# A change to a kernel

A Trainium2 kernel in raw Bass. Each change is traced through the code before it is run; then its result is given, and at the end why.

## The inputs

From the reference program:

~~~python
D_MODEL = 1024
BATCH = 1
SEQ = 1024
DEPTH = 2
D_MIX = D_MODEL
DN_HEADS = 4
DN_DK = 128
DN_DV = 128
DN_CONV = 4
DN_CHUNK = 64
DN_WIDTH = DN_HEADS * DN_DV
DN_KEY_WIDTH = DN_HEADS * DN_DK
GLA_HEADS = 4
GLA_DK = 64
GLA_DV = 128
GLA_GATE_RANK = 16
GLA_TAU = 16.0
GLA_CHUNK = 16
GLA_WIDTH = GLA_HEADS * GLA_DV
GLA_KEY_WIDTH = GLA_HEADS * GLA_DK
IN_SIZES = (DN_KEY_WIDTH, DN_KEY_WIDTH, DN_WIDTH,
            DN_WIDTH,
            DN_HEADS, DN_HEADS,
            GLA_KEY_WIDTH, GLA_KEY_WIDTH, GLA_WIDTH,
            GLA_WIDTH,
            GLA_GATE_RANK)
D_IN_PROJ = 3 * 512 + 512 + 4 + 4 + 256 + 256 + 512 + 512 + 16
DEEPNORM_ALPHA = (2.0 * DEPTH) ** 0.25
DEEPNORM_BETA = (8.0 * DEPTH) ** -0.25
NORM_EPS = 1e-6
GRID_W = 64
N_HEADS = 16
HEAD_DIM = D_MODEL // N_HEADS
NA_ROWS = 8
NA_COLS = 16
NA_QCOLS = NA_COLS
NA_KCOLS = 2 * NA_COLS
GQA_KV_HEADS = 4
GQA_GROUP = N_HEADS // GQA_KV_HEADS
Q_BLOCK = 128
ROPE_THETA = 10000.0
N_GROUPS = 4
TOP_K = 2
def setup_inputs(seed=0):
    out = dict(first_inputs(seed))
    for name, value in second_inputs(seed + 1).items():
        if name != "x":
            out[name + "_2"] = value
    return out
def setup_inputs(seed=0):
    import zlib
    import numpy as np
    out = dict(_drawn_inputs(seed))
    spreads = {}
    factors = {'gla_gate_b': 3.873,
     'dn_norm_g': 7.421,
     'gla_norm_g': 6.919,
     'ada_b_2': 4.082,
     'na_rpb_2': 8.0,
     'gqa_q_norm_2': 33.707,
     'gqa_k_norm_2': 28.215,
     'moe_b_group_2': 8.0,
     'moe_b_expert_2': 6.409}
    for name, (base, spread) in spreads.items():
        noise = np.random.default_rng([zlib.crc32(name.encode()), seed]).standard_normal(out[name].shape)
        drawn = base * np.exp(spread * noise) if base else spread * noise
        out[name] = __import__('jax').numpy.asarray(drawn.astype(out[name].dtype))
    for name, factor in factors.items():
        out[name] = (out[name] * factor).astype(out[name].dtype)
    return out
~~~

## The kernel

This version passes the check below. Parts that the changes do not touch are left out, as marked.

~~~python
import itertools
import numpy as np
import concourse.bass as bass
from concourse import mybir
F32 = mybir.dt.float32
I32 = mybir.dt.int32
ALU = mybir.AluOpType
ACT = mybir.ActivationFunctionType
AX = mybir.AxisListType
P = 128
SEQ = 1024
D = 1024
NT = SEQ // P
NK = D // P
HALF = 512
DEPTH = 2
ALPHA = (2.0 * DEPTH) ** 0.25
NEG = -1e30
NA_ROWS, NA_COLS, NA_KEY_ROWS, NA_KEY_COLS = 8, 16, 12, 32
NA_KEYS = NA_KEY_ROWS * NA_KEY_COLS
DN_HEADS, GLA_HEADS, DN_DK, GLA_DK, GLA_DV, RANK = 4, 4, 128, 64, 128, 16
# ... lines 22 to 60 left out
    for n, first in enumerate((np.maximum(column - 8, 0), column, np.minimum(column + 8, 16))):
        t[:, K_COLS + n * NA_KEY_COLS:K_COLS + (n + 1) * NA_KEY_COLS] = np.where((key >= first) & (key < first + 16), 0, NEG)
    key = i[:, :NA_KEY_ROWS]
    for n, first in enumerate((np.maximum(row - 4, 0), np.minimum(row, 4))):
# ... lines 65 to 75 left out
class Steps:
    def __init__(self, engine, semaphore):
        self.engine, self.semaphore, self.count = engine, semaphore, 0
    def settle(self, instruction):
        self.count += 1
        instruction.then_inc(self.semaphore, 1)
        self.engine.wait_ge(self.semaphore, self.count)
# ... lines 83 to 93 left out
    m.ps = nc.alloc_psum_tensor("ps", [P, 8, HALF], F32)
    m.const = sb("const", [P, K_WIDTH])
    m.x_tok = sb("x_tok", [P, NT, D])
    m.xT = sb("xT", [P, NK, SEQ])
    m.mixT = sb("mixT", [P, NK, SEQ])
    m.work = sb("work", [P, 20 * SEQ])
# ... lines 100 to 114 left out
def more_memory(nc, m):
# ... lines 116 to 121 left out
    m.x_dram = nc.dram_tensor("scratch_x", [SEQ, D], F32, kind="Internal").ap()
    m.one, m.eps6, m.eps5 = sb("one", [P, 1]), sb("eps6", [P, 1]), sb("eps5", [P, 1])
# ... lines 124 to 128 left out
    m.mods = nc.dram_tensor("scratch_mods", [DEPTH, 6 * D], F32, kind="Internal").ap()
# ... lines 130 to 132 left out
    m.index = sb("index", [P, QUARTERS], I32)
# ... lines 134 to 136 left out
    m.spare = sb("spare", [P, 3 * HALF + 2 * HD + 512])
# ... lines 138 to 150 left out
MOD_PAIRS = (0, 1, 2, 3, 4, 6)
BEGUN_OUT, BEGUN_TILES = 6, 4
# ... lines 153 to 158 left out
        for name, bank in DELTA_PIECES if kind == DELTA else GATED_PIECES:
# ... lines 160 to 162 left out
def advance(work, n):
    for _ in range(n):
        next(work, None)
# ... lines 166 to 169 left out
def halves(ap):
    return [ap[:, half * HALF:(half + 1) * HALF] for half in range(2)]
# ... lines 172 to 187 left out
    b.X, b.XT, b.BT, b.T1 = unit[15], unit[16], unit[17:19], unit[19]
    b.wT, b.u, b.vn = b.BT[0], b.T1, b.X
    b.raw, b.kT, b.qT, b.vT = unit[20:23], unit[23], unit[24], unit[25]
# ... lines 191 to 211 left out
    b.S, b.rT = m.state, m.rows[64:64 + RANK, :]
# ... lines 213 to 222 left out
def hybrid_stage(nc, m, l, a):
# ... lines 224 to 241 left out
    x_back, z_silued, c_ready, upper_ready = (s[f"signal_{n}"] for n in range(71, 75))
# ... lines 243 to 257 left out
        bank, n = place[job, name]
# ... lines 259 to 261 left out
        bank, n = place[job, name]
# ... lines 263 to 267 left out
    with nc.Block() as block:
        @block.sync
        def _(sp):
# ... lines 271 to 327 left out
            for job, kind in enumerate(JOBS[1:], 1):
                before = job - 1
                pairs = iter(range(len(MOD_PAIRS) * (job - 2), len(MOD_PAIRS) * (job - 1)) if job >= 2 else ())
# ... lines 331 to 366 left out
        def _(pe):
# ... lines 368 to 506 left out
            def norm_sums(job):
                first = norms_before[job]
# ... lines 509 to 675 left out
            first = prologue(0)
# ... lines 677 to 697 left out
        def _(act):
# ... lines 699 to 791 left out
            def norm_roots(job):
                first = norms_before[job]
# ... lines 794 to 901 left out
            first = prologue(0)
# ... lines 903 to 911 left out
        def _(pool):
            st = Steps(pool, s["pool_step"])
# ... lines 914 to 966 left out
        def _(dve):
            st = Steps(dve, s["dve_step"])
# ... lines 969 to 1043 left out
            def mix(job):
                first, g = norms_before[job], job - DN_HEADS
# ... lines 1046 to 1057 left out
            def modulate(j, slot):
# ... lines 1059 to 1070 left out
            def delta_body(j, work):
# ... lines 1072 to 1095 left out
                for c in range(NT):
                    at = slice(c * P, (c + 1) * P)
                    dve.wait_ge(ws_ready, NT * j + c + 1)
                    dve.tensor_tensor(b.vn[:, at], b.u[:, at], m.ps[:, 2, c % 2 * P:(c % 2 + 1) * P],
                                      ALU.subtract).then_inc(vn_ready, 1)
# ... lines 1101 to 1109 left out
            def gated_body(j, work):
# ... lines 1111 to 1113 left out
                def exponent(n):
                    size = 2 * LEVELS[n]
                    blocks = B.rearrange("p (b n) -> p b n", n=size)
# ... lines 1117 to 1145 left out
                for i in range(n_levels + 1):
# ... lines 1147 to 1154 left out
                    if i == 4:
                        dve.tensor_tensor(chunks(b.k_dec), chunks(B)[:, :, P - 1:P].to_broadcast([P, NT, P]), chunks(B),
                                          ALU.subtract).then_inc(kd_diff, 1)
# ... lines 1158 to 1176 left out
            for n, (t, g) in enumerate(groups):
                if n % 2 == 0:
                    dve.wait_ge(turned_x, n + 1)
                    dve.tensor_copy(m.xT[:, 4 * g:4 * g + 4, t * P:(t + 1) * P], chunks(m.ps[:, n % 6, :])).then_inc(
# ... lines 1181 to 1203 left out
            first = prologue(0)
# ... lines 1205 to 1219 left out
    for dst, src in rows:
        sp.dma_start(dst, src.partition_broadcast(P)).then_inc(semaphore, 16)
def load_out_weights(sp, m, w_out, semaphore):
    for k in range(0, NK, 2):
        sp.dma_start(m.xT[:, k:k + 2, :], w_out[k * P:(k + 2) * P, :].rearrange("(k p) n -> p k n", p=P)).then_inc(
            semaphore, 16)
def out_stage(nc, m, ln_g, ln_b, eps, gate=None, modulate=None, x_store=None, background=None, begun=0):
# ... lines 1227 to 1236 left out
    with nc.Block() as block:
        @block.sync
        def _(sp):
            if gate is not None:
                load_rows(sp, [(gate_row, gate)], gate_loaded)
            load_rows(sp, [(g_row, ln_g), (b_row, ln_b)], rows_loaded)
            if modulate is not None:
                load_rows(sp, [(scale_row, modulate[1]), (shift_row, modulate[0])], shift_loaded)
            if background is not None:
                background(sp)
        @block.tensor
        def _(pe):
            def turn(n):
                pe.wait_ge(h_done if modulate is not None else x_done, n + 1)
                if n:
                    pe.wait_ge(copied, 2 * n)
                src = h[n % 3] if modulate is not None else m.x_tok[:, order[n], :]
                for half in range(2):
                    for k in range(4):
                        last = pe.transpose(m.ps[:, 6 + half, k * P:(k + 1) * P],
                                            src[:, (4 * half + k) * P:(4 * half + k + 1) * P], ident(m))
                    last.then_inc(turned, 1)
            for n, t in enumerate(order):
                if n >= 3:
                    pe.wait_ge(y_taken, n - 2)
                first = 0 if t == 0 else begun if t in part_of else 0
                for half in range(2):
                    for k in range(begun if t < BEGUN_TILES else 0, NK):
                        last = pe.matmul(m.ps[:, 2 * (n % 3) + half, :], m.mixT[:, k, t * P:(t + 1) * P],
                                         m.xT[:, k, half * HALF:(half + 1) * HALF],
                                         start=(k == first), stop=(k == NK - 1))
                last.then_inc(y_ready, 1)
                if n >= 2:
                    turn(n - 2)
            turn(NT - 2)
            turn(NT - 1)
        @block.scalar
        def _(act):
            def copy_out(n):
                t = order[n]
                for half in range(2):
                    act.wait_ge(turned, 2 * n + half + 1)
                    act.copy(m.mixT[:, 4 * half:4 * half + 4, t * P:(t + 1) * P],
                             chunks(m.ps[:, 6 + half, :])).then_inc(copied, 1)
            act.preload_act_table_set("natural_log_exp_and_others")
            for n, t in enumerate(order):
                root = m.cols[:, t:t + 1]
                act.wait_ge(var_ready, n + 1)
                act.activation(root, m.moments[:, t, 1:2], ACT.Ln, bias=eps[:]).then_inc(ln_ready, 1)
                act.wait_ge(ln_ready, n + 1)
                act.activation(root, root, ACT.Exp, scale=-0.5).then_inc(root_ready, 1)
                if n >= 2:
                    copy_out(n - 2)
                if x_store is not None:
                    act.wait_ge(x_done, n + 1)
                    act.dma_start(x_store[t * P:(t + 1) * P, :], m.x_tok[:, t, :]).then_inc(x_stored, 16)
            copy_out(NT - 2)
            copy_out(NT - 1)
            if x_store is not None:
                act.wait_ge(x_stored, 16 * NT)
        @block.vector
        def _(dve):
# ... lines 1299 to 1303 left out
            for n, t in enumerate(order):
# ... lines 1305 to 1327 left out
                dve.scalar_tensor_tensor(x, x, m.moments[:, t, 0:1], g_row, ALU.subtract, ALU.mult).then_inc(centred, 1)
# ... lines 1329 to 1341 left out
    m.xT, m.mixT = m.mixT, m.xT
HD = 64
GRID = 64
def relative_bias(sp, m, a):
# ... lines 1346 to 1351 left out
    zeros = m.work[0:NA_COLS, 14 * SEQ + HALF:14 * SEQ + HALF + 12 * NA_KEY_COLS]
    for first in (0, 244, 248, 252):
        sp.dma_start(m.bias_dram[:, first:first + 4, :, :].rearrange("c r t k -> c (r t k)"), zeros).then_inc(s["stored"], 16)
    with sp.Fori(0, NA_COLS) as i:
        for kind in range(3):
            dst = m.bias_dram[bass.ds((NA_COLS - 1) - i, 1), 4:244, kind, :]
            sp.dma_start(dst.rearrange("a (j p) k -> p (a j) k", p=120),
# ... lines 1359 to 1365 stand in the diff
BIAS_LOADS = 16 * NA_ROWS
MOVES = 16 * 16
OUT_BEGUN = ((0, 0, 6), (0, 1, 7), (1, 0, 2))
def neighbourhood_stage(nc, m, a):
    s = m.sem
    loaded = s["loaded_a"], s["loaded_b"], s["loaded_c"]
    bias_loaded, moved, masked = (s["loaded_d"], s["loaded_e"]), s["prefetched"], s["signal_0"]
# ... lines 1373 to 1379 stand in the diff
    at = [8 * SEQ]
    def take(n):
        at[0] += n
        assert at[0] <= 20 * SEQ
        return m.work[:, at[0] - n:at[0]]
    v_tiles = [take(16 * P).rearrange("p (g b n) -> p g b n", b=HALF_TILES, n=P) for _ in range(2)]
    bias = [take(6 * NA_KEYS).rearrange("p (h r n) -> p h r n", h=2, n=3 * NA_KEY_COLS) for _ in range(2)]
    prob = [[take(NA_KEYS) for _ in range(2)] for _ in range(2)]
    probT = take(2 * NA_KEYS).rearrange("p (h n) -> p h n", h=2)
# ... lines 1389 to 1394 stand in the diff
            def load_weights(j, pair):
                load_columns(sp, w[j], a["na_w_qkv_2"][0], pair * P + (2 - j) * D, P, loaded[j])
            def load_bias(u):
                pair, half = divmod(u, 2)
                for row in range(NA_ROWS):
                    first = 4 + pair * 30 + 7 - 4 * half - row
                    src = m.bias_dram[:, first:first + 30, :, :].rearrange("c (h r) t k -> c h (r t k)", h=2)
                    sp.dma_start(bias[u % 2][row * NA_COLS:(row + 1) * NA_COLS, :, :, :].rearrange("p h r n -> p h (r n)"),
                                 src[:, :, 0:3 * NA_KEYS]).then_inc(bias_loaded[u % 2], 16)
            def move_values(pair):
                tiles = v.rearrange("p (g e n) -> p e g n", e=2, n=P)
                for row in range(4):
                    for b, first in enumerate(NA_FIRST_KEY):
                        src = row % 2 * GRID + first
                        sp.dma_start(v_tiles[pair % 2][row * NA_KEY_COLS:(row + 1) * NA_KEY_COLS, :, b, :],
                                     tiles[src:src + NA_KEY_COLS, row // 2, :, :]).then_inc(moved, 16)
            for j in range(3):
                load_weights(j, 0)
            for pair in range(pairs):
                if pair:
                    sp.wait_ge(biased, 2 * NT * (pair - 1) + NT)
                load_bias(2 * pair)
                sp.wait_ge(projected, PIECES * pair + 2)
                if pair + 1 < pairs:
# ... lines 1419 to 1452 stand in the diff
                        for n in range(4 * NK):
                            t, k = 4 * j + n // NK, n % NK
                            last = pe.matmul(m.ps[:, bank, n // NK * P:(n // NK + 1) * P],
                                             m.xT[:, k, t * P:(t + 1) * P], w[0][:, k, :],
                                             start=(k == 0), stop=(k == NK - 1))
                            if n == 4 * NK - 1:
                                last.then_inc(projected, 1)
                            if n % 4 == 3:
                                yield
            def scores(i):
                pair, t = divmod(i, NT)
# ... lines 1464 to 1471 stand in the diff
                    last = pe.matmul(m.ps[:, head, 0:NA_KEYS].rearrange("p (r c) -> p r c", c=NA_KEY_COLS),
                                     q[pair % 2][d, t * P:(t + 1) * P],
                                     keys[:, 4 * half:4 * half + NA_KEY_ROWS,
                                          NA_FIRST_KEY[b]:NA_FIRST_KEY[b] + NA_KEY_COLS], start=True, stop=True)
                last.then_inc(scored, 1)
            def turn(i):
# ... lines 1478 to 1481 left out
                for head, done in enumerate((turned_a, turned_b)):
# ... lines 1483 to 1485 left out
                    last.then_inc(done, 1)
            def weigh(i):
                pair, t = divmod(i, NT)
                half, tile = divmod(t, HALF_TILES)
                blocks = NA_KEYS // P
# ... lines 1491 to 1502 left out
            def begin_out():
                pe.wait_ge(out_loaded, 16 * (NK // 2))
                for t, half, bank in OUT_BEGUN:
                    for k in range(pairs - 1):
                        pe.matmul(m.ps[:, bank, :], m.mixT[:, k, t * P:(t + 1) * P], m.xT[:, k, half * HALF:(half + 1) * HALF],
# ... lines 1508 to 1512 left out
            for i in range(count):
                pair, t = divmod(i, NT)
                if t == 0:
                    work = project(pair + 1) if pair + 1 < pairs else begin_out()
# ... lines 1517 to 1543 stand in the diff
                    p = prob[i % 2][head]
                    act.activation(p, p, ACT.Exp, bias=top[:, column(i, head)], scale=-1.0,
                                   accum_out=total[:, column(i, head)]).then_inc(exponent, 1)
            for piece in range(PIECES):
                evict(piece)
# ... lines 1549 to 1555 stand in the diff
                    for piece in range(done[0], done[1]):
                        evict(PIECES + piece)
                act.wait_ge(turned_a, i + 1)
                if i:
                    act.wait_ge(weighed, i)
                act.copy(probT[:, 0, :], m.ps[:, 3, 0:NA_KEYS]).then_inc(copied_a, 1)
# ... lines 1562 to 1570 stand in the diff
                tile = bias[u % 2][:, head, :, :]
                masks.settle(dve.scalar_tensor_tensor(tile, tile, -1.0, each_chunk(columns_of, NA_KEY_ROWS),
                                                      ALU.mult, ALU.subtract))
                masks.settle(dve.tensor_tensor(tile, tile, spread(rows, 3 * NA_KEY_COLS), ALU.subtract))
            def add_bias(i):
                pair, t = divmod(i, NT)
                half, b = divmod(t, HALF_TILES)
# ... lines 1578 to 1580 left out
                for head in range(2):
                    by_rows = [ap.rearrange("p (r c) -> p r c", c=NA_KEY_COLS) for ap in
                               (prob[i % 2][head], m.ps[:, head, 0:NA_KEYS])]
                    kind = slice(NA_KIND[b] * NA_KEY_COLS, (NA_KIND[b] + 1) * NA_KEY_COLS)
# ... lines 1585 to 1598 left out
            def finish(i):
                pair, t = divmod(i, NT)
                half, b = divmod(t, HALF_TILES)
                tokens = m.mixT[:, pair, half * HALF:(half + 1) * HALF].rearrange("p (r c) -> p r c", c=GRID)
                dve.wait_ge(weighed, i + 1)
                dve.tensor_copy(tokens[:, :, b * NA_COLS:(b + 1) * NA_COLS],
# ... lines 1605 to 1624 stand in the diff
ROPE_HALF = 16
def rope_table():
    t = np.arange(SEQ, dtype=np.int32)
    pos = np.stack([t // GRID, t % GRID], axis=-1).astype(np.float32)
# ... lines 1629 to 1635 left out
GQA_WIDE, GQA_BEGUN = (GROUP + 2) * HD, NT // 2
def first_bank(piece):
# ... lines 1638 to 1667 left out
def load_group_weights(sp, weights, w, g, semaphores):
    for (dst, col, n), semaphore in zip(((slice(0, 4 * HD), g * 4 * HD, 4 * HD),
                                         (slice(4 * HD, 5 * HD), g * HD + D, HD),
                                         (slice(5 * HD, 6 * HD), g * HD + (D + KV_HEADS * HD), HD)), semaphores):
        load_columns(sp, w[:, :, dst], weights, col, n, semaphore)
def grouped_query_stage(nc, m, a):
    s = m.sem
    loaded, tables = s["loaded_a"], s["loaded_b"]
# ... lines 1676 to 1694 left out
    with nc.Block() as block:
        @block.sync
        def _(sp):
            sp.dma_start(gain_q, a["gqa_q_norm_2"][0].partition_broadcast(P)).then_inc(tables, 16)
            sp.dma_start(gain_k, a["gqa_k_norm_2"][0].partition_broadcast(P)).then_inc(tables, 16)
            sp.dma_start(rope, a["rope"].rearrange("(t p) n -> p t n", p=P)).then_inc(tables, 16)
            for g in range(1, KV_HEADS):
                sp.wait_ge(projected, GQA_PIECES * (g - 1) + NT - GQA_BEGUN)
                load_group_weights(sp, a["gqa_w_qkv_2"][0], w, g, (loaded,) * 3)
            sp.wait_ge(projected, GQA_PIECES * (KV_HEADS - 1) + NT - GQA_BEGUN)
            load_out_weights(sp, m, a["gqa_w_o_2"][0], s["stored"])
            sp.wait_ge(s["stored"], 16 * (NK // 2))
        @block.tensor
        def _(pe):
            def project(g):
                for n in range(GQA_PIECES):
                    piece = piece_number(g, n)
# ... lines 1712 to 1714 left out
                    if bank == 7:
                        pe.wait_ge(evicted, piece)
                    elif piece >= NT:
                        pe.wait_ge(evicted, piece - NT + 1)
                    if n == 0:
                        pe.wait_ge(loaded, 48 * g)
                    if n < NT:
                        for k in range(NK):
                            last = pe.matmul(m.ps[:, bank, 0:WIDE], m.xT[:, k, n * P:(n + 1) * P], w[:, k, :],
                                             start=(k == 0), stop=(k == NK - 1))
                            if k == NK - 1:
                                last.then_inc(projected, 1)
                            if k % 2 == 1:
                                yield
                    else:
# ... lines 1730 to 1737 left out
                        last.then_inc(projected, 1)
                        yield
            def scores(i):
# ... lines 1741 to 1743 left out
                if i == 0:
                    pe.wait_ge(evicted, GQA_EARLY)
                elif i == NT // 2:
                    pe.wait_ge(evicted, GQA_LATE_PIECE + 2)
                elif i % 16 == 0:
                    pe.wait_ge(evicted, GQA_PIECES * (g + 1))
# ... lines 1750 to 1777 left out
            first = project(0)
# ... lines 1779 to 1798 left out
        def _(act):
            def evict(g, n):
                piece = piece_number(g, n)
                if piece >= GQA_BEGUN:
                    act.wait_ge(projected, piece + 1 - GQA_BEGUN)
                if n < NT:
                    act.copy(raw[:, n, :], m.ps[:, first_bank(piece), 0:WIDE]).then_inc(evicted, 1)
                    if n % half_tiles == half_tiles - 1:
                        half = n // half_tiles
                        tiles = slice(half * half_tiles, (half + 1) * half_tiles)
                        act.wait_ge(evicted, GQA_PIECES * g + n + 1)
# ... lines 1810 to 1816 left out
                        else:
                            act.activation(square, raw[:, tiles, 0:n_norm * HD], ACT.Square).then_inc(squared, 1)
                else:
                    half, j = divmod(n - NT, 3) if g else FIRST_TURNS[n - NT]
                    dst = q[g % 2][j] if j < 2 else k2[g % 2]
                    act.copy(dst[:, half * HALF:(half + 1) * HALF], m.ps[:, first_bank(piece), :]).then_inc(evicted, 1)
            def take_root(g, half):
                act.wait_ge(summed, 2 * g + half + 1)
                roots = root_heads[:, :, QUERIES] if (g, half) == (0, 1) else root_heads
                act.activation(roots, roots, ACT.Ln, bias=m.eps6[:], scale=1.0 / HD).then_inc(s["signal_19"], 1)
                act.wait_ge(s["signal_19"], 2 * g + half + 1)
                act.activation(roots, roots, ACT.Exp, scale=-0.5).then_inc(rooted, 1)
            def take_key_root():
                act.wait_ge(k_summed, 1)
                roots = root_heads[:, :, KEY]
                act.activation(roots, roots, ACT.Ln, bias=m.eps6[:], scale=1.0 / HD).then_inc(k_ln, 1)
                act.wait_ge(k_ln, 1)
                act.activation(roots, roots, ACT.Exp, scale=-0.5).then_inc(k_rooted, 1)
            def copy_out(i, head):
# ... lines 1836 to 1838 left out
                act.copy(probT[i % 2][head][0], m.ps[:, 4, :]).then_inc(copied_4, 1)
# ... lines 1840 to 1856 left out
            for i in range(count):
                g, n = divmod(i, 16)
                more = g + 1 < KV_HEADS
                units = sum(sum(units_of(g, before)) for before in range(n))
                done = [pieces_done(units + x) for x in (0, units_of(g, n)[0], sum(units_of(g, n)))]
# ... lines 1862 to 1878 left out
        def rotate(engine, st, g, half, of=slice(0, n_norm)):
# ... lines 1880 to 1882 left out
            engine.wait_ge(k_squared if of == KEY else squared, 1 if of == KEY else 2 * g + half + 1)
            if of != QUERIES:
                engine.tensor_copy(v[g % 2][:, tiles, :], raw[:, tiles, 5 * HD:6 * HD]).then_inc(v_ready, 1)
# ... lines 1886 to 1910 left out
        def _(pool):
            st = Steps(pool, s["pool_step"])
            pool.wait_ge(scaled, 1)
            rotate(pool, st, 0, 1, QUERIES)
            for g in range(1, KV_HEADS):
                for half in range(2):
                    rotate(pool, st, g, half)
        @block.vector
        def _(dve):
# ... lines 1920 to 1946 left out
            st = Steps(dve, s["dve_step"])
# ... lines 1948 to 1980 left out
N_GROUPS, PER_GROUP, N_EXPERTS, D_EXPERT, TOP_K = 4, 8, 32, 512, 2
# ... lines 1982 to 1989 left out
N_BLOCKS = N_FIXED + OVERFLOW
# ... lines 1991 to 2001 left out
def blocks_in_turn():
# ... lines 2003 to 2005 left out
    while wide or middle or narrow:
        ahead = strips - 3 * len(order)
        of = narrow if ahead > 0 and len(narrow) > 1 else wide or middle or narrow if ahead < 0 else middle or wide or narrow
# ... lines 2009 to 2013 left out
    for w, block in enumerate(order):
# ... lines 2015 to 2021 left out
def out_route_stage(nc, m, l, a, ln_g, ln_b, gate, modulate, x_affine=None, begun=()):
# ... lines 2023 to 2029 left out
    early, late, last = (["early", 0], ["late", 0], ["last", 0])
# ... lines 2031 to 2040 left out
    top_g, g_id, first, prob, den = (take(late, NT, 1) for _ in range(5))
    prod, chosen, key = take(late, NT * N_EXPERTS), take(late, NT, PER_GROUP), take(late, NT, PER_GROUP)
    top_e, e_loc, e2 = take(late, NT, 2), take(late, NT, 2), take(late, NT, 1)
    pairs = TOP_K * NT
# ... lines 2045 to 2049 left out
    larger, before = take(late, N_EXPERTS, N_EXPERTS), take(early, N_EXPERTS)
    blocks = take(last, pairs, N_BLOCKS)
# ... lines 2052 to 2066 left out
    with nc.Block() as block:
# ... lines 2068 to 2157 left out
        def _(act):
            def copy_out(t):
                for half in range(2):
                    act.wait_ge(turned, 2 * t + half + 1)
                    act.copy(m.mixT[:, 4 * half:4 * half + 4, t * P:(t + 1) * P],
                             chunks(m.ps[:, 6 + half, :])).then_inc(copied, 1)
            act.preload_act_table_set("natural_log_exp_and_others")
            for t in range(NT):
                root = m.cols[:, t:t + 1]
                act.wait_ge(var_ready, t + 1)
                act.activation(root, m.moments[:, t, 1:2], ACT.Ln, bias=m.eps5[:]).then_inc(ln_ready, 1)
                act.wait_ge(ln_ready, t + 1)
                act.activation(root, root, ACT.Exp, scale=-0.5).then_inc(root_ready, 1)
                if t:
                    copy_out(t - 1)
            copy_out(NT - 1)
            for n, part in enumerate((diff, e2)):
                act.wait_ge(exp_in, n + 1)
                act.activation(part, part, ACT.Exp).then_inc(exp_out, 1)
        @block.gpsimd
        def _(pool):
            pool.iota(tokens_i, pattern=[[P, NT]], base=0, channel_multiplier=1).then_inc(tokens_made, 1)
            pool.wait_ge(slots_ready, 1)
            pool.wait_ge(h_stored, 16 * NT)
            for g in range(strips_of(0)):
                gather_strip(pool, m, experts.x[0][:, g, :], m.slots[:, g, 0:1]).then_inc(gathered, 16)
            pool.wait_ge(gathered, 16 * strips_of(0))
        @block.vector
        def _(dve):
            st = Steps(dve, s["dve_step"])
# ... lines 2188 to 2348 left out
    m.xT, m.mixT = m.mixT, m.xT
# ... lines 2350 to 2364 left out
    here, other, work = (t.rearrange("p a n -> p (a n)") for t in (turned_place[:], other_place[:], m.work[:].unsqueeze(1)))
# ... lines 2366 to 2390 left out
    def strip_sums(bank, rows=slice(0, P)):
# ... lines 2392 to 2430 left out
    def _(act):
        for n in range(n_blocks):
            act.wait_ge(up_ready, n + 1)
            if n >= 2:
                act.wait_ge(h_turned, n - 1)
            act.activation(b.act[n % 2][:, 0:strips[n], :], strip_sums(2 + 2 * (n % 2))[:, 0:strips[n], 0:P], ACT.Silu).then_inc(silued, 1)
# ... lines 2437 to 2475 left out
def experts_stage(nc, m, a, l, gate, ln_rows=(), columns=()):
# ... lines 2477 to 2485 left out
    with nc.Block() as block:
# ... lines 2487 to 2531 left out
        def _(pool):
            def scatter(n):
                pool.wait_ge(y_copied, n + 1)
                at = TURNS[n]
                for g in range(strips_of(at)):
                    scatter_strip(pool, m, b.y[n % 2][:, g, :], m.targets[:, g, at:at + 1]).then_inc(scattered[n % 2], 16)
            ahead = 5
            for n in range(1, N_FIXED):
                if n >= 2:
                    pool.wait_ge(x_turned, n - 1)
                at = TURNS[n]
                for g in range(strips_of(at)):
                    gather_strip(pool, m, b.x[n % 2][:, g, :], m.slots[:, g, at:at + 1]).then_inc(gathered[n % 2], 16)
                if n >= ahead:
                    scatter(n - ahead)
            for n in range(N_FIXED - ahead, N_FIXED):
                scatter(n)
            for n in range(N_FIXED - 2, N_FIXED):
                pool.wait_ge(scattered[n % 2], strips_before(n))
        def loaded(n, part, half):
# ... lines 2552 to 2559 left out
        expert_engines(nc, m, block, b, [strips_of(at) for at in TURNS], WEIGHTS, loaded,
                       lambda n: (gathered[n % 2], strips_before(n)), lambda n: (scattered[n % 2], strips_before(n)))
    end_stage(nc, m)
    overflow_blocks = nc.values_load(m.overflow[0:1, OVERFLOW:OVERFLOW + 1], min_val=0, max_val=OVERFLOW)
    with nc.If(overflow_blocks > 0):
        with nc.Fori(0, OVERFLOW) as o:
            with nc.If(overflow_blocks > o):
                with nc.Block() as block:
                    @block.sync
                    def _(sp):
                        expert = sp.value_load(m.overflow[0:1, bass.ds(o, 1)], min_val=0, max_val=N_EXPERTS - 1)
                        load_expert(sp, m, a, l, b, 0, expert, (gate_up_loaded[0], down_loaded[0]))
                    @block.gpsimd
                    def _(pool):
                        pool.tensor_copy(m.index[:].unsqueeze(2), m.slots[:, :, bass.ds(o + N_FIXED, 1)]).then_inc(s["pool_step"], 1)
                        pool.wait_ge(s["pool_step"], 1)
                        for g in range(QUARTERS):
                            gather_strip(pool, m, b.x[0][:, g, :], m.index[:, g:g + 1]).then_inc(m.pool_dma[l]["gathered_more"], 16)
                        pool.wait_ge(m.pool_dma[l]["gathered_more"], (o + 1) * 16 * QUARTERS)
                        pool.sem_inc(tokens_ready, 1)
                        pool.tensor_copy(m.index[:].unsqueeze(2), m.targets[:, :, bass.ds(o + N_FIXED, 1)]).then_inc(s["pool_step"], 1)
                        pool.wait_ge(s["pool_step"], 2)
                        pool.wait_ge(y_copied, 1)
                        for g in range(QUARTERS):
                            scatter_strip(pool, m, b.y[0][:, g, :], m.index[:, g:g + 1]).then_inc(
                                m.pool_dma[l]["scattered_more"], 16)
                        pool.wait_ge(m.pool_dma[l]["scattered_more"], (o + 1) * 16 * QUARTERS)
# ... lines 2587 to 2592 left out
def combine_stage(nc, m, l, out=None, first_weights=None):
# ... lines 2594 to 2598 left out
    ln_g, ln_b, shift, scale = [m.cols2[:, 8 * n:8 * n + 8] for n in range(4)]
# ... lines 2600 to 2605 left out
    with nc.Block() as block:
        @block.sync
        def _(sp):
            for t in range(NT):
                sp.dma_start(y_both[t], m.y_dram[t * TOP_K * P:(t + 1) * TOP_K * P, :].rearrange(
                    "(p c) d -> p (c d)", c=TOP_K)).then_inc(y_loaded[t], 16)
            if out is None:
                load_group_weights(sp, first_weights, group_buffers(m).w, 0, first_loaded)
                for loaded in first_loaded:
                    sp.wait_ge(loaded, 16)
            if out is not None:
                for t in range(NT):
                    sp.wait_ge(x_done, t + 1)
                    sp.dma_start(out[t * P:(t + 1) * P, :], m.x_tok[:, t, :]).then_inc(out_stored, 16)
                sp.wait_ge(out_stored, 16 * NT)
        @block.tensor
        def _(pe):
            if out is not None:
                return
            w = group_buffers(m).w
            def turn(t):
                pe.wait_ge(normed, t + 1)
                if t >= 2 and t % 2 == 0:
                    pe.wait_ge(copied_a, ACT_TURNED * (t // 2))
                    pe.wait_ge(copied_b, (NK - ACT_TURNED) * (t // 2))
                for k in range(NK):
                    last = pe.transpose(m.ps[:, k // 2, k % 2 * 2 * P + t % 2 * P:k % 2 * 2 * P + (t % 2 + 1) * P],
                                        m.x_tok[:, t, k * P:(k + 1) * P], ident(m))
                last.then_inc(turned, 1)
            def begin_projection(n):
                for loaded in first_loaded:
                    pe.wait_ge(loaded, 16)
                pe.wait_ge(copied_a, ACT_TURNED * (n // 2 + 1))
                pe.wait_ge(copied_b, (NK - ACT_TURNED) * (n // 2 + 1))
                for k in range(NK):
                    pe.matmul(m.ps[:, 4 + n, 0:GQA_WIDE], m.xT[:, k, n * P:(n + 1) * P], w[:, k, :],
                              start=(k == 0), stop=(k == NK - 1))
            for t in range(3):
                turn(t)
            for n in range(GQA_BEGUN):
                begin_projection(n)
                turn(3 + n)
            turn(NT - 1)
# ... lines 2649 to 2652 left out
        def _(act):
# ... lines 2654 to 2660 left out
            def moments(t):
                act.wait_ge(x_mixed, t + 1)
                act.activation(scrap, m.x_tok[:, t, :], ACT.Copy, accum_out=x_sum[:, t:t + 1]).then_inc(x_summed, 1)
# ... lines 2664 to 2688 left out
        def _(dve):
            st = Steps(dve, s["dve_step"])
# ... lines 2691 to 2721 left out
            if out is None:
# ... lines 2723 to 2725 left out
                dve.tensor_tensor(shift, shift, ln_b, ALU.add).then_inc(columns_ready, 1)
# ... lines 2727 to 2746 left out
def program(nc, a, out):
    m = make_memory(nc)
    more_memory(nc, m)
    mods = [[m.mods[l, n * D:(n + 1) * D] for n in range(6)] for l in range(DEPTH)]
    for l in range(DEPTH):
        hybrid_stage(nc, m, l, a)
        if l + 1 < DEPTH:
# ... lines 2754 to 2760 stand in the diff
        else:
            grouped_query_stage(nc, m, a)
        x_affine = (a["ln_g_2"][l - 1, 1], a["ln_b_2"][l - 1, 1]) if l else None
        out_route_stage(nc, m, l, a, a["ln_g_2"][l, 0], a["ln_b_2"][l, 0], mods[l][2], mods[l][3:5], x_affine,
                        begun=OUT_BEGUN if l % 2 == 0 else ())
        ln_rows = a["ln_g_2"][l, 1], a["ln_b_2"][l, 1]
        if l + 1 < DEPTH:
            experts_stage(nc, m, a, l, mods[l][5], columns=(*ln_rows, *mods[l + 1][0:2]))
            combine_stage(nc, m, l, first_weights=a["gqa_w_qkv_2"][0])
        else:
            experts_stage(nc, m, a, l, mods[l][5], ln_rows)
# ... lines 2772 to 2789 left out
~~~

## The check

Each version is built for the chip and then run in the instruction-level simulator with its race detector on. The run must end, and the outputs must be finite and agree with the reference within bounds. A version can fail by a data race, a semaphore race, a deadlock, NaN or inf, wrong values, a read of memory that it has not written, or a refusal by the build. The simulator fills memory that was never written with NaN and refuses most reads of bytes that still belong to an earlier tile.

## Change 1, to the kernel above

~~~diff
--- before.py
+++ after.py
@@ -1359,7 +1359,14 @@
                          rows[:, :, bass.ds(i + (48 - 8 * kind), NA_KEY_COLS)]).then_inc(s["stored"], 16)
     sp.wait_ge(s["stored"], 16 * (3 * NA_COLS + 4))
 NA_STEPS = NT * (D // P)
-PIECES = 6
+PIECES = 9
+UNITS = [(3, 3)] * (NT - 2) + [(3, 2), (2, 1)]
+P1, P6, P2, P5, P7, P3, P4 = range(2, PIECES)
+ACT_READS, DVE_READS = (0, 1, P1, P2), (P6, P5, P7, P3, P4)
+def pieces_after(units):
+    return units // 8 if units < 16 else 2 + (units - 16) // 4
+def block_of(xT, token_half, k_half):
+    return xT[:, k_half * NK // 2:(k_half + 1) * NK // 2, token_half * HALF:(token_half + 1) * HALF]
 HALF_TILES = GRID // NA_COLS
 NA_FIRST_KEY = (0, 8, 24, 32)
 NA_KIND = (0, 1, 1, 2)
@@ -1373,7 +1380,12 @@
     out_loaded = s["stored"]
     (projected, evicted, scored, biased, exponent, inverted, normalised, turned_a, turned_b, copied_a, copied_b,
      weighed, finished) = (s[f"signal_{n}"] for n in range(1, 14))
+    added, x_sums_ready, w_scaled, w_sums_ready, x_back = (s[f"signal_{n}"] for n in range(14, 19))
     pairs, count = D // P, NA_STEPS
+    blocks = [m.spare[:, n * HALF:(n + 1) * HALF].rearrange("p (k n) -> p k n", n=P) for n in range(3)]
+    base = m.spare[:, 3 * HALF:4 * HALF]
+    A11, A12, A21, A22 = (block_of(m.xT, n // 2, n % 2) for n in range(4))
+    S1, S2, S3, S4 = (m.x_tok[:, 2 * n:2 * n + 2, :].rearrange("p a (b n) -> p (a b) n", n=HALF) for n in range(4))
     w = [m.work[:, j * SEQ:(j + 1) * SEQ].rearrange("p (k n) -> p k n", k=NK) for j in range(3)]
     q, kT = ([m.work[:, (3 + 2 * j + n) * SEQ:(4 + 2 * j + n) * SEQ] for n in range(2)] for j in range(2))
     v = m.work[:, 7 * SEQ:8 * SEQ]
@@ -1389,6 +1401,11 @@
     top, total, inverse = m.cols[:, 0:32], m.cols[:, 32:64], m.cols2[:, 0:32]
     def column(i, head):
         return slice(2 * (i % 16) + head, 2 * (i % 16) + head + 1)
+    def done_by(pair, t):
+        units = sum(sum(of) for of in UNITS[:t])
+        return [PIECES * pair + pieces_after(n) for n in (units, units + UNITS[t][0], units + sum(UNITS[t]))]
+    B11, B21, B12, B22 = (w[2 - n // 2][:, n % 2 * NK // 2:(n % 2 + 1) * NK // 2, :] for n in range(4))
+    T1, (T2, T3, T4) = B12, blocks
     with nc.Block() as block:
         @block.sync
         def _(sp):
@@ -1419,34 +1436,50 @@
                     load_weights(0, pair + 1)
                 if pair >= 2:
                     sp.wait_ge(weighed, NT * (pair - 1))
-                sp.wait_ge(evicted, PIECES * pair + 2)
+                sp.wait_ge(evicted, len(ACT_READS) * pair + 2)
                 move_values(pair)
-                sp.wait_ge(projected, PIECES * pair + 4)
-                if pair + 1 < pairs:
-                    load_weights(1, pair + 1)
                 if pair:
                     sp.wait_ge(biased, 2 * NT * pair)
                 load_bias(2 * pair + 1)
-                sp.wait_ge(projected, PIECES * pair + 6)
+                sp.wait_ge(projected, PIECES * (pair + 1))
                 if pair + 1 < pairs:
-                    load_weights(2, pair + 1)
+                    for j in range(1, 3):
+                        load_weights(j, pair + 1)
             load_out_weights(sp, m, a["na_w_o_2"][0], out_loaded)
+            for t in range(NT):
+                sp.dma_start(m.x_tok[:, t, :], m.x_dram[t * P:(t + 1) * P, :]).then_inc(x_back, 16)
             sp.wait_ge(out_loaded, 16 * (NK // 2))
+            sp.wait_ge(x_back, 16 * NT)
         @block.tensor
         def _(pe):
+            factors = {P1: (B11, A11), P2: (B21, A12), P3: (B22, S4), P4: (T4, A22), P5: (T1, S1), P6: (T2, S2), P7: (T3, S3)}
+            def wait_bank(piece):
+                if piece >= 2:
+                    pair, j = divmod(piece - 2, PIECES)
+                    if j in ACT_READS:
+                        pe.wait_ge(evicted, len(ACT_READS) * pair + ACT_READS.index(j) + 1)
+                    else:
+                        pe.wait_ge(added, len(DVE_READS) * pair + DVE_READS.index(j) + 1)
             def project(pair):
                 for j in range(PIECES):
-                    piece, bank = PIECES * pair + j, 6 + j % 2
-                    if piece >= 2:
-                        pe.wait_ge(evicted, piece - 1)
-                    if j % 2 == 0:
-                        pe.wait_ge(loaded[j // 2], 16 * (pair + 1))
+                    piece = PIECES * pair + j
+                    bank = 6 + piece % 2
+                    wait_bank(piece)
+                    if j == 0:
+                        pe.wait_ge(loaded[0], 16 * (pair + 1))
+                    elif j == P1:
+                        pe.wait_ge(w_scaled, pair + 1)
+                    elif j == P6:
+                        pe.wait_ge(w_sums_ready, pair + 1)
+                        if pair == 0:
+                            pe.wait_ge(x_sums_ready, 4)
                     if j >= 2:
-                        for k in range(NK):
-                            last = pe.matmul(m.ps[:, bank, :], w[j // 2][:, k, :],
-                                             m.xT[:, k, j % 2 * HALF:(j % 2 + 1) * HALF],
-                                             start=(k == 0), stop=(k == NK - 1))
-                            if k == NK - 1:
+                        of_w, of_x = factors[j]
+                        for k in range(NK // 2):
+                            last = pe.matmul(m.ps[:, bank, :], of_w[:, k, :], of_x[:, k, :],
+                                             start=(k == 0 and j not in (P2, P3, P4)),
+                                             stop=(k == NK // 2 - 1), skip_group_check=j in (P2, P3, P4))
+                            if k == NK // 2 - 1:
                                 last.then_inc(projected, 1)
                             yield
                     else:
@@ -1464,8 +1497,11 @@
                 half, b = divmod(t, HALF_TILES)
                 if i:
                     pe.wait_ge(biased, 2 * i)
-                if b == 0:
-                    pe.wait_ge(evicted, PIECES * pair + 5 + half)
+                if t == 0:
+                    pe.wait_ge(evicted, len(ACT_READS) * (pair + 1))
+                    pe.wait_ge(added, len(DVE_READS) * pair + 4)
+                elif t == HALF_TILES:
+                    pe.wait_ge(added, len(DVE_READS) * (pair + 1))
                 for head in range(2):
                     d = slice(64 * head, 64 * head + 64)
                     keys = kT[pair % 2][d, :].rearrange("p (r c) -> p r c", c=GRID)
@@ -1517,27 +1553,30 @@
                 if i + 1 < count:
                     scores(i + 1)
                 if pair + 1 < pairs or t >= 3:
-                    advance(work, 3 if pair + 1 < pairs else 2)
+                    advance(work, UNITS[t][0] if pair + 1 < pairs else 2)
                 turn(i)
                 if pair + 1 < pairs or t >= 3:
-                    advance(work, 3 if t < NT - 1 else 4)
+                    advance(work, UNITS[t][1] if pair + 1 < pairs else 3 if t < NT - 1 else 4)
                 weigh(i)
         @block.scalar
         def _(act):
             def evict(piece):
                 pair, j = divmod(piece, PIECES)
-                half = slice(j % 2 * HALF, (j % 2 + 1) * HALF)
-                src = m.ps[:, 6 + j % 2, :]
+                if j not in ACT_READS:
+                    return
+                src = m.ps[:, 6 + piece % 2, :]
                 if j == 0 and pair:
                     act.wait_ge(moved, MOVES * pair)
                 act.wait_ge(projected, piece + 1)
                 if j < 2:
-                    act.copy(v[:, half], src).then_inc(evicted, 1)
-                elif j < 4:
-                    act.copy(kT[pair % 2][:, half], src).then_inc(evicted, 1)
+                    act.copy(v[:, j * HALF:(j + 1) * HALF], src).then_inc(evicted, 1)
+                elif j == P1:
+                    if pair:
+                        act.wait_ge(added, len(DVE_READS) * pair)
+                    act.copy(base, src).then_inc(evicted, 1)
                 else:
-                    act.mul(q[pair % 2][:, half].rearrange("p (b r c) -> p r b c", b=HALF_TILES, c=NA_COLS),
-                            src.rearrange("p (r b c) -> p r b c", b=HALF_TILES, c=NA_COLS), -HD ** -0.5).then_inc(evicted, 1)
+                    act.copy(q[pair % 2][:, 0:HALF].rearrange("p (b r c) -> p r b c", b=HALF_TILES, c=NA_COLS),
+                             src.rearrange("p (r b c) -> p r b c", b=HALF_TILES, c=NA_COLS)).then_inc(evicted, 1)
             def exp(i):
                 for head in range(2):
                     act.wait_ge(biased, 2 * i + head + 1)
@@ -1549,7 +1588,7 @@
             exp(0)
             for i in range(count):
                 pair, t = divmod(i, NT)
-                done = [PIECES * pair + (6 * t + n) // 8 for n in (0, 3, 6)]
+                done = done_by(pair, t)
                 if i + 1 < count:
                     exp(i + 1)
                 if pair + 1 < pairs:
@@ -1562,9 +1601,44 @@
                 if pair + 1 < pairs:
                     for piece in range(done[1], done[2]):
                         evict(PIECES + piece)
+        @block.gpsimd
+        def _(pool):
+            st = Steps(pool, s["pool_step"])
+            for pair in range(pairs):
+                for j in range(1, 3):
+                    pool.wait_ge(loaded[j], 16 * (pair + 1))
+                pool.tensor_scalar(w[2], w[2], -HD ** -0.5, None, ALU.mult).then_inc(w_scaled, 1)
+                pool.wait_ge(w_scaled, pair + 1)
+                st.settle(pool.tensor_tensor(T3, B22, B12, ALU.subtract))
+                st.settle(pool.tensor_tensor(T1, B12, B11, ALU.subtract))
+                st.settle(pool.tensor_tensor(T2, B22, T1, ALU.subtract))
+                pool.tensor_tensor(T4, B21, T2, ALU.subtract).then_inc(w_sums_ready, 1)
         @block.vector
         def _(dve):
             masks = Steps(dve, masked)
+            def add(piece):
+                pair, j = divmod(piece, PIECES)
+                if j not in DVE_READS:
+                    return
+                first = len(DVE_READS) * pair
+                src = m.ps[:, 6 + piece % 2, :]
+                low, high = halves(kT[pair % 2])
+                dve.wait_ge(projected, piece + 1)
+                if j == P6:
+                    dve.wait_ge(evicted, len(ACT_READS) * pair + 3)
+                    dve.tensor_tensor(base, base, src, ALU.add).then_inc(added, 1)
+                elif j == P5:
+                    dve.wait_ge(added, first + 1)
+                    dve.tensor_tensor(high, base, src, ALU.add).then_inc(added, 1)
+                elif j == P7:
+                    dve.wait_ge(added, first + 2)
+                    dve.tensor_tensor(high, high, src, ALU.add).then_inc(added, 1)
+                elif j == P3:
+                    dve.tensor_tensor(low, base, src, ALU.add).then_inc(added, 1)
+                else:
+                    dve.tensor_tensor(q[pair % 2][:, HALF:].rearrange("p (b r c) -> p r b c", b=HALF_TILES, c=NA_COLS),
+                                      *(ap.rearrange("p (r b c) -> p r b c", b=HALF_TILES, c=NA_COLS) for ap in (base, src)),
+                                      ALU.add).then_inc(added, 1)
             columns_of = m.const[:, K_COLS:K_COLS + 3 * NA_KEY_COLS]
             def mask(u, head):
                 rows = m.const[:, K_ROWS + u % 2 * NA_KEY_ROWS:K_ROWS + (u % 2 + 1) * NA_KEY_ROWS]
@@ -1605,20 +1679,36 @@
                                 m.ps[:, 5, 0:P].rearrange("p (r c) -> p r c", c=NA_COLS)).then_inc(finished, 1)
             def wait_bias(u):
                 dve.wait_ge(bias_loaded[u % 2], BIAS_LOADS * (u // 2 + 1))
+            dve.tensor_tensor(S1, A21, A22, ALU.add).then_inc(x_sums_ready, 1)
+            dve.wait_ge(x_sums_ready, 1)
+            dve.tensor_tensor(S2, S1, A11, ALU.subtract).then_inc(x_sums_ready, 1)
+            dve.tensor_tensor(S3, A11, A21, ALU.subtract).then_inc(x_sums_ready, 1)
+            dve.wait_ge(x_sums_ready, 2)
+            dve.tensor_tensor(S4, A12, S2, ALU.subtract).then_inc(x_sums_ready, 1)
             wait_bias(0)
             mask(0, 0)
             mask(0, 1)
+            for piece in range(PIECES):
+                add(piece)
             add_bias(0)
             normalise(0)
             for i in range(count):
                 u, b = divmod(i, HALF_TILES)
+                pair, t = divmod(i, NT)
+                done = done_by(pair, t)
                 if i + 1 < count:
                     add_bias(i + 1)
                     normalise(i + 1)
                 if u + 1 < 2 * pairs and b in (1, 2):
                     wait_bias(u + 1)
                     mask(u + 1, b - 1)
+                if pair + 1 < pairs:
+                    for piece in range(done[0], done[1]):
+                        add(PIECES + piece)
                 copy_out(i)
+                if pair + 1 < pairs:
+                    for piece in range(done[1], done[2]):
+                        add(PIECES + piece)
                 finish(i)
     end_stage(nc, m)
 KV_HEADS, GROUP = 4, 4
@@ -2754,7 +2844,7 @@
             out_stage(nc, m, a["ln_g"][l], a["ln_b"][l], m.eps6, x_store=m.x_dram, begun=BEGUN_OUT,
                       background=lambda sp: relative_bias(sp, m, a))
         else:
-            out_stage(nc, m, a["ln_g"][l], a["ln_b"][l], m.eps6, modulate=mods[0][0:2], begun=BEGUN_OUT)
+            out_stage(nc, m, a["ln_g"][l], a["ln_b"][l], m.eps6, modulate=mods[0][0:2], x_store=m.x_dram, begun=BEGUN_OUT)
     for l in range(DEPTH):
         if l % 2 == 0:
             neighbourhood_stage(nc, m, a)
~~~

### Trace

1. Hunks in order.
 - Constants: `PIECES` goes 6 to 9, with `UNITS`, P1..P7 indices, `ACT_READS`, `DVE_READS`, `pieces_after` and `block_of`.
 - Stage head: signals 14 to 18, three 512-wide blocks and `base` in `m.spare`, A blocks of `m.xT`, S1..S4 over `m.x_tok`.
 - `done_by`, B blocks of w[2] and w[1]; T1 aliases B12.
 - Sync: w[1], w[2] load after all nine pieces; `x_tok` is reloaded from `x_dram`.
 - PE: new factors and bank waits, banks `6 + piece % 2`.
 - `scores`: new waits. Advance counts come from `UNITS`.
 - ACT: reads v, v, P1, P2.
 - Pool: scales w[2], forms T1..T4.
 - DVE: forms S1..S4, adds P6, P5, P7, P3, P4.
 - Program: the second `out_stage` also stores x to `m.x_dram`.

2. Is the algebra right? w[2] is loaded at column 0 (q) and w[1] at D (k), so B11,B21 are q's k-halves and B12,B22 are k's. S1=A21+A22, S2=S1-A11, S3=A11-A21, S4=A12-S2; T1=B12-B11, T2=B22-T1, T3=B22-B12, T4=B21-T2. These are Winograd's sums with T4 negated.
 C11=P1+P2, C12=P1+P6+P5+P3, C21=P1+P6+P7+P4, C22=P1+P6+P5+P7.
 The code makes base=P1, then +P6. high=base+P5, then +P7 = C22. low=base+bank(P5+P3)=C12. q high=base+bank(P7+P4)=C21. q low=bank(P1+P2). The scale -1/8 is a power of two applied before the sums. All four are right.

3. Do the accumulating pieces meet the right bank? For pair 0, P1 is piece 2 (bank 6), P6 3 (7), P2 4 (6), P5 5 (7), P7 6 (6), P3 7 (7), P4 8 (6). Pair 1 flips parity: P1 is 11 (7), P2 13 (7), P5 14 (6), P3 16 (6). Each `start=False` piece is two after its partner. By the Trainium skill's PSUM page, a matmul without the first flag adds where the bit is set, and the partner's 512-column start set them all. No start falls between in that bank. `skip_group_check` is on exactly these three.

4. Can PE write a bank that ACT or DVE is reading? `wait_bank(4)` gives j=2, evicted 3: `base` has been copied before P2 adds. `wait_bank(7)` gives j=5, added 2. `wait_bank(8)` gives j=6, added 3. Piece 9 gives j=7, added 4; piece 10 gives j=8, added 5. A middle one, piece 38, comes from 36: pair 4, j=0, evicted 17. The other reader always has the other bank. No collision.

5. Are the unit counts consistent? v pieces yield 8 each, the rest 4: 16+28=44. `UNITS` sums 6*6+5+3=44. At t=3, after 24 units, `pieces_after` gives 4 (through P6). At t=6: 36, 39, 41 give 7, 7, 8; P3 is drained in the second slot. At t=7: 41, 43, 44 give 8, 8, 9, so P4 is drained there.

6. Can PE stall inside an advance for a drain placed later? P5 starts at unit 28 (t=4, second slot) and needs P6, drained by DVE at t=3. P7 starts at 32 (t=5, first slot) and needs P2, finished at 28 and drained by ACT at t=4. P3 starts at 36 and needs P5, drained in t=5's first slot. P4 starts at 40 and needs P7, finished at 36 and drained at t=5. At t=7 `scores(i + 1)` enters the next pair before P4 is finished: it waits added 5*pair+4, which is P3, drained at t=6. No cycle.

7. Does that wait suffice for the keys? Half 0 reads key rows 0 to 11, so both `low` and `high`. `high` is final at added 3, `low` at 4; q low is covered by evicted 4*(pair+1). Half 1 reads q high and waits added 5*(pair+1). All bytes are written first.

8. DVE and ACT hazards on `base` and `high`. P6 waits evicted 4*pair+3. P5 waits added first+1. P7 waits first+2 before `high` in place. P3 and P4 read a `base` already settled. The next P1 copy waits added 5*pair, all earlier reads. q and kT alternate; `add` follows `add_bias(i+1)` and ACT's drain follows `exp(i+1)`, whose `biased` wait implies finished scores. The old buffer is free by then.

9. Pool hazards. T3 reads B12 and settles before T1 overwrites it; T2 waits T1, T4 waits T2. Scaling waits both loads. PE's P1 waits `w_scaled`, P6 waits `w_sums_ready`, and P2 follows P6. Loads of w[1], w[2] for the next pair wait projected 9*(pair+1); the next Pool round waits those loads, so T blocks have no reader left. Operands are all SBUF, and each element stays in its partition, so the skill's Pool cross-core warning does not bite.

10. DVE legality: one PSUM input per instruction, fp32 outputs, three free dimensions r=8, b=4, c=16 on source and destination. S2 waits S1 and S4 waits count 2, which S2 must meet first, since the Trainium skill's PSUM page calls VectorE's queue strict FIFO and both increments come from it. `m.spare` has 1536+128+512=2176 columns; 2048 are used.

11. Sync order: load_bias(0) precedes the first `projected` wait, so DVE's mask before its first adds cannot block the banks. For pair p, load_bias(2p+1) waits biased 16p, reached at t=6 of the previous pair, before its use at t=1. Evicted 4*pair+2 is both v pieces.

12. Ends: output weights replace `m.xT` after projected 72; S sums read it before PE's P6 could pass x_sums_ready 4. `begin_out` advances first at t=3, after `scores(60)` waited added 40, so banks 6 and 7 are drained. The `x_tok` reload also follows projected 72, and full count 128 is awaited.

13. Is `x_dram` the right x? The second `out_stage` stores each tile after `x_done` and waits 16*NT. Does `x_done` rise with `modulate` set, and is x unchanged afterwards? The DVE lines that would show it are left out. The printed h buffers are separate (`h[n % 3]`), so turning does not need x altered. ACT reaches the wait in trip n after root(n) and copy_out(n-2), neither of which needs trip n's `x_done`, so no printed cycle appears. The earlier users of `x_dram` are in closed stages.

14. Weighing: no fault is shown. The riskiest new access is the destruction of `m.x_tok` by S1..S4, closed by `x_store=m.x_dram` and `sp.wait_ge(x_back, 16 * NT)`; the remaining doubt is the unseen `x_done` path and any unseen user of `m.spare`. The version is expected to pass.

Verdict before the run: it passes the check (chance of passing: 84 in 100).

### Result

The version passed the check. It also gave the right result on a Trainium2 chip.

## Why change 1 passed

A near version failed with a data race:

~~~text
RaceCondition: Single-core race (core 0)
READ(sb_work) without proper synchronization with prior op WRITE(sb_work) that updates loaded_c to 16, but this READ only waited on loaded_c >= 0 since its last clear or decrement (272 increments before that are not counted). The prior op is SDMA packets on HWDGE queue of SP (qSPDynamicHW) engines 0,1,2,3,4,5,6,7,8,9,10,11,12,13,14,15 (#315 on engine 0).
[cut]
~~~

From that version to this one:

~~~diff
--- before.py
+++ after.py
@@ -1381,5 +1381,5 @@
     (projected, evicted, scored, biased, exponent, inverted, normalised, turned_a, turned_b, copied_a, copied_b,
      weighed, finished) = (s[f"signal_{n}"] for n in range(1, 14))
-    added, x_sums_ready, w_sums_ready, x_back = (s[f"signal_{n}"] for n in range(14, 18))
+    added, x_sums_ready, w_scaled, w_sums_ready, x_back = (s[f"signal_{n}"] for n in range(14, 19))
     pairs, count = D // P, NA_STEPS
     blocks = [m.spare[:, n * HALF:(n + 1) * HALF].rearrange("p (k n) -> p k n", n=P) for n in range(3)]
@@ -1469,5 +1469,5 @@
                         pe.wait_ge(loaded[0], 16 * (pair + 1))
                     elif j == P1:
-                        pe.wait_ge(loaded[1], 16 * (pair + 1))
+                        pe.wait_ge(w_scaled, pair + 1)
                     elif j == P6:
                         pe.wait_ge(w_sums_ready, pair + 1)
@@ -1608,5 +1608,6 @@
                 for j in range(1, 3):
                     pool.wait_ge(loaded[j], 16 * (pair + 1))
-                st.settle(pool.tensor_scalar(w[2], w[2], -HD ** -0.5, None, ALU.mult))
+                pool.tensor_scalar(w[2], w[2], -HD ** -0.5, None, ALU.mult).then_inc(w_scaled, 1)
+                pool.wait_ge(w_scaled, pair + 1)
                 st.settle(pool.tensor_tensor(T3, B22, B12, ALU.subtract))
                 st.settle(pool.tensor_tensor(T1, B12, B11, ALU.subtract))
~~~

The easiest place to break is the first Winograd piece. `factors` gives P1 `(B11, A11)`, and B11 is a half of `w[2]`. That buffer is filled under `loaded[2]`, which is `loaded_c`, and then scaled in place by Pool. PE may therefore read it only after both the load and the scaling.

The line that keeps this right is `pe.wait_ge(w_scaled, pair + 1)`. Pool increments `w_scaled` only after waiting for both loads, and the increment sits on the scaling instruction.

The near version had `pe.wait_ge(loaded[1], 16 * (pair + 1))`, which guards `w[1]`. Its message shows a read of `sb_work` against the SP queue's write that takes `loaded_c` to 16, with that read waiting only for 0. The message does not name the reader; it is likely the P1 matmul of pair 0. The same piece could also meet Pool's scaling of `w[2]`; no run shows that second conflict.

Pool's own wait on `w_scaled` replaces the `settle`, so T1 and T4 still read a finished B11 and B21 in `w[2]`; T3 reads only `w[1]`, which is not scaled. P6 waits for `w_sums_ready`, and P2, which reads B21, follows it. The deciding rule comes from the message and the code: a read must be ordered behind the completion of the write that fills its bytes, here the load that increments `loaded_c`.

The trace in hindsight. The forecast was right. Step 9 decided it: P1 waits for `w_scaled`, and scaling waits for both loads. The near version's scaling also waited for both loads, but its P1 lacked the wait for `w_scaled`. The recount agrees: 44 units, `projected` 72, `added` 40, `biased` 16p, 2176 columns in `m.spare`, and piece 38 waiting for `evicted` 17. Step 13 rested on left-out lines, namely where `x_done` rises with `modulate` set and whether x then stays unchanged. The pass and the correct chip result settle that doubt, and step 14's doubt about unseen users of `m.spare`, for this version.

To carry over. When a change reorders matmul operands or scales weights in place, map each alias back to its buffer, here B11 to `w[2]`. Then check that its first reader waits for that buffer's load and for the last in-place write, not for a sibling's load.
